# A change to a kernel

A Trainium2 kernel in Tile for eight cores. Each change is traced through the code before it is run; then its result is given, and at the end why.

## The inputs

From the reference program:

~~~python
D_MODEL = 2048
BATCH = 1
SEQ = 512
DEPTH = 1
HEAD_DIM = 128
BLOCK = 128
EPS = 1e-6
A_PATTERNS = ((128, 1), (512, 4), (2048, 16))
A_GROUPS = 3
A_HEADS_PER_GROUP = 4
A_HEADS = A_GROUPS * A_HEADS_PER_GROUP
A_OUT = A_HEADS_PER_GROUP * HEAD_DIM
B_Q_HEADS = 8
B_KV_HEADS = 2
B_WINDOW = 128
B_OUT = B_Q_HEADS * HEAD_DIM
C_HEADS = 4
C_OUT = C_HEADS * 2 * HEAD_DIM
N_MEM = 256
M_HEADS = 4
M_OUT = M_HEADS * HEAD_DIM
N_BRANCH = 4
BRANCH_WIDTHS = (A_OUT, B_OUT, C_OUT, M_OUT)
BRANCH_TOTAL = A_OUT + B_OUT + C_OUT + M_OUT
QK_A_Q, QK_A_K, QK_B_Q, QK_B_K, QK_C_Q, QK_C_K, QK_M_Q, QK_M_K = 0, 1, 2, 3, 4, 5, 6, 7
N_QK_NORMS = 8
N_LAMBDA_VECS = 4
D_IN = sum(IN_SIZES)
kernel_name = "hybrid_dilated_swa_diff_memory_gated"
_drawn_inputs = setup_float32
def setup_float32(seed: int = 0) -> dict:
    key = jax.random.key(0)
    ks = jax.random.split(key, 13)
    f = jnp.float32
    nrm = jax.random.normal
    x = nrm(ks[0], (BATCH, SEQ, D_MODEL), f)
    mem = nrm(ks[1], (BATCH, N_MEM, D_MODEL), f)
    norm_g = 1.0 + 0.02 * nrm(ks[2], (DEPTH, D_MODEL), f)
    w_in = nrm(ks[3], (DEPTH, D_MODEL, D_IN), f) * (D_MODEL ** -0.5)
    b_gate = 0.1 * nrm(ks[4], (DEPTH, N_BRANCH, D_MODEL), f)
    qk_gain = 1.0 + 0.02 * nrm(ks[5], (DEPTH, N_QK_NORMS, HEAD_DIM), f)
    sinks = 0.5 * nrm(ks[6], (DEPTH, B_Q_HEADS), f)
    lam = 0.1 * nrm(ks[7], (DEPTH, N_LAMBDA_VECS, HEAD_DIM), f)
    subln_g = 1.0 + 0.02 * nrm(ks[8], (DEPTH, 2 * HEAD_DIM), f)
    mem_norm_g = 1.0 + 0.02 * nrm(ks[9], (DEPTH, D_MODEL), f)
    w_mem_kv = nrm(ks[10], (DEPTH, D_MODEL, 2 * M_HEADS * HEAD_DIM), f) * (D_MODEL ** -0.5)
    row_scale = jnp.concatenate([jnp.full((w,), w ** -0.5, f) for w in BRANCH_WIDTHS])
    w_branch = nrm(ks[11], (DEPTH, BRANCH_TOTAL, D_MODEL), f) * row_scale[None, :, None]
    w_out = nrm(ks[12], (DEPTH, D_MODEL, D_MODEL), f) * (D_MODEL ** -0.5)
    return {"x": x, "mem": mem, "norm_g": norm_g, "w_in": w_in, "b_gate": b_gate,
            "qk_gain": qk_gain, "sinks": sinks, "lam": lam, "subln_g": subln_g,
            "mem_norm_g": mem_norm_g, "w_mem_kv": w_mem_kv, "w_branch": w_branch, "w_out": w_out}
def setup_float32(seed=0):
    import zlib
    import numpy as np
    out = dict(_drawn_inputs(seed))
    spreads = {}
    factors = {'norm_g': 5.199,
     'b_gate': 5.198,
     'qk_gain': 7.945,
     'sinks': 5.99,
     'subln_g': 8.0,
     'mem_norm_g': 8.0}
    for name, (base, spread) in spreads.items():
        noise = np.random.default_rng([zlib.crc32(name.encode()), seed]).standard_normal(out[name].shape)
        drawn = base * np.exp(spread * noise) if base else spread * noise
        out[name] = __import__('jax').numpy.asarray(drawn.astype(out[name].dtype))
    for name, factor in factors.items():
        out[name] = (out[name] * factor).astype(out[name].dtype)
    return out
def setup_inputs():
    return {k: jnp.asarray(v).astype(jnp.bfloat16) for k, v in setup_float32(0).items()}
~~~

## The kernel

This version passes the check below. Parts that the changes do not touch are left out, as marked.

~~~python
import numpy as np
import concourse.bass as bass
from concourse import mybir
from concourse.libnrt import (
    PhysicalAddress,
    get_dma_mask_from_physical,
    logical_to_physical_core_id,
)
BF = mybir.dt.bfloat16
F16 = mybir.dt.float16
F32 = mybir.dt.float32
A = mybir.AluOpType
AF = mybir.ActivationFunctionType
AX = mybir.AxisListType
GROUPS = [list(range(8))]
D = 2048
KT = 16
EPS = 1e-6
SCALE = 128.0**-0.5
LAM_INIT = 0.2
NEG = -1e30
BIG = 3e38
OFF_AQ, OFF_AK, OFF_AV = 0, 1536, 3072
OFF_BQ, OFF_BK, OFF_BV = 4608, 5632, 5888
OFF_CQ, OFF_CK, OFF_CV = 6144, 7168, 8192
OFF_MQ = 9216
OFF_ZA, OFF_ZB, OFF_ZC, OFF_ZM = 9728, 10240, 11264, 12288
OFF_G = 12800
def input_shard_spec():
    return {}
def _tables():
    q = np.arange(128)
    d4 = 4 * (q[None, :] - q[:, None])
    return np.where((d4 <= 0) & (d4 % 16 == 0), d4, NEG).astype(np.float32)
def _core_vec():
    out = np.zeros((8, 8), np.float32)
    for c in range(8):
        p = c // 2
        sl = [2.0 ** (-2 * (p + 1)), 2.0 ** -(2 * p + 1), 2.0 ** -(2 * p + 2)]
        out[c, 0:3] = sl
        out[c, 3:6] = [-v for v in sl]
    return out
def kernel(tc, ins, outs):
    import ml_dtypes
    from contextlib import ExitStack
    nc = tc.nc
    out_d = outs[0][0]
    pid = nc.partition_id()
    p = pid // 2
    s = pid % 2
    w_in = ins["w_in"][0].rearrange("(k q) c -> q k c", q=128)
    w_mem = ins["w_mem_kv"][0].rearrange("(k q) c -> q k c", q=128)
    w_br = ins["w_branch"][0].rearrange("(k q) c -> q k c", q=128)
    w_o = ins["w_out"][0].rearrange("(k q) c -> q k c", q=128)
    x_par = ins["x"][0].rearrange("(j two) d -> two j d", two=2)
    mem = ins["mem"][0]
    tab_d = nc.inline_tensor(_tables().astype(ml_dtypes.bfloat16), name="dist_tab")
    cv_d = nc.inline_tensor(_core_vec(), name="core_vec")
    with ExitStack() as st:
        cp = st.enter_context(tc.sbuf_pool(name="cp", bufs=1))
        wp = st.enter_context(tc.sbuf_pool(name="wp", bufs=1))
        tp = st.enter_context(tc.sbuf_pool(name="tp", bufs=1))
        pp = st.enter_context(tc.psum_pool(name="pp", bufs=1))
        def ps_proj(name="pj"):
            return pp.tile([128, 512], F32, name=name, tag="pj", bufs=3)
        def ps_ss(name="ss"):
            return pp.tile([128, 512], F32, name=name, tag="ss", bufs=1)
        def ps_sc(name="sc"):
            return pp.tile([128, 512], F32, name=name, tag="sc", bufs=2)
        def ps_t(name="pt", dtype=F16):
            return pp.tile([128, 8, 128], dtype, name=name, tag="pt", bufs=1)
        def ps_o(name="po"):
            return pp.tile([128, 256], F32, name=name, tag="po", bufs=1)
        def behind(ins_, first):
            tc.add_manual_dep(
                ins_.ins,
                first.ins.name,
                mybir.DependencyInfo(mybir.DependencyClass.NoSync, mybir.DependencyReason.DATA),
                reason="issue order",
            )
        chain = []
        def chained(ins_):
            if chain:
                if chain[0] is not None:
                    behind(ins_, chain[0])
                chain[0] = ins_
        def mm(*args, **kw):
            chained(nc.tensor.matmul(*args, **kw))
        def tr(*args):
            chained(nc.tensor.transpose(*args))
        vrow = cp.tile([16, 128], BF, name="vrow")
        xr = [tp.tile([128, D], BF, name=f"xr{b}", tag="xr", bufs=2) for b in range(2)]
        for b in range(2):
            for cols in (slice(0, 1024), slice(1024, 2048)):
                nc.sync.dma_start(
                    out=xr[b][:, cols],
                    in_=x_par[bass.ds(s, 1), b * 128 : b * 128 + 128, cols].rearrange("o j d -> (o j) d"),
                )
            if b == 0:
                nc.sync.dma_start(out=vrow[:], in_=ins["norm_g"][0].rearrange("(k q) -> k q", q=128))
        nc.scalar.preload_act_table_set("natural_log_exp_and_others")
        queue = []
        def stream(out, in_, depth=2):
            ins_ = nc.sync.dma_start(out=out, in_=in_).ins
            if len(queue) >= depth:
                tc.add_manual_dep(
                    ins_,
                    queue[-depth],
                    mybir.DependencyInfo(mybir.DependencyClass.Sync, mybir.DependencyReason.DATA),
                    reason="queue depth",
                )
            queue.append(ins_.name)
        def wload(name, parts):
            t = wp.tile([128, KT, 256], BF, name=name, tag="w", bufs=6)
            c = 0
            for src, off, n in parts:
                stream(t[:, :, c : c + n], src[:, :, bass.ds(off, n)])
                c += n
            return t
        wcv = wp.tile([128, KT, 256], BF, name="wcv", tag="w", bufs=6)
        for half in range(2):
            ks = slice(half * 8, half * 8 + 8)
            stream(wcv[:, ks, :], w_in[:, ks, bass.ds(OFF_CV + p * 256, 256)], depth=3)
        wck = wp.tile([128, KT, 256], BF, name="wck", tag="w", bufs=6)
        stream(wck[:], w_in[:, :, bass.ds(OFF_CK + p * 256, 256)], depth=3)
        vrow2 = cp.tile([38, 128], BF, name="vrow2")
        nc.sync.dma_start(out=vrow2[0:16, :], in_=ins["mem_norm_g"][0].rearrange("(k q) -> k q", q=128))
        nc.sync.dma_start(out=vrow2[16:24, :], in_=ins["qk_gain"][0])
        for dt in range(2):
            nc.sync.dma_start(
                out=vrow2[24 + 4 * dt : 28 + 4 * dt, :], in_=ins["b_gate"][0][:, bass.ds(pid * 256 + dt * 128, 128)]
            )
        nc.sync.dma_start(out=vrow2[32:36, :], in_=ins["lam"][0])
        nc.sync.dma_start(out=vrow2[36:38, :], in_=ins["subln_g"][0].rearrange("(k q) -> k q", q=128))
        wcq = wload("wcq", [(w_in, OFF_CQ + p * 256, 256)])
        cv = cp.tile([128, 8], F32, name="cv")
        nc.sync.dma_start(out=cv[:], in_=cv_d[bass.ds(pid, 1), :].to_broadcast([128, 8]))
        wbq = wload("wbq", [(w_in, OFF_BQ + p * 256, 256)])
        wg = {}
        wg[2] = wload("wg2", [(w_in, OFF_G + 2 * D + pid * 256, 256)])
        raw = tp.tile([128, 3072], BF, name="raw", tag="raw")
        D16 = 2 * 770 + 1026 + 128
        nc.sync.dma_start(out=raw[:, D16 : D16 + 128], in_=tab_d[:, :])
        snk16 = cp.tile([128, 2], BF, name="snk16")
        nc.sync.dma_start(out=snk16[:], in_=ins["sinks"][0:1, bass.ds(p * 2, 2)].to_broadcast([128, 2]))
        wzc = wload("wzc", [(w_in, OFF_ZC + p * 256, 256)])
        wbkv = wload("wbkv", [(w_in, OFF_BK + (p // 2) * 128, 128), (w_in, OFF_BV + (p // 2) * 128, 128)])
        from concourse.masks import make_identity
        id16 = cp.tile([128, 128], F16, name="id16")
        idb = cp.tile([128, 128], BF, name="idb")
        make_identity(nc, id16[:])
        make_identity(nc, idb[:])
        ones = cp.tile([128, 128], BF, name="ones")
        nc.vector.memset(ones[:], 1.0 / 128)
        wsrc = tp.tile([128, 512], BF, name="wsrc", tag="sq", bufs=2)
# ... lines 156 to 158 left out
        def warm(n):
            for _ in range(n):
                mm(wps[:], ones[:], wsrc[:], start=True, stop=True)
        warm(8)
        epst = cp.tile([128, 1], F32, name="epst")
        nc.vector.memset(epst[:], EPS)
        hall = cp.tile([128, 2, KT, 256], F16, name="hall")
        cm = cp.tile([128, 1024], F16, name="cm")
        co = cp.tile([128, 1024], F16, name="co")
        bm = cp.tile([128, 256], F16, name="bm")
        bkv = cp.tile([128, 4, 256], F16, name="bkv")
        mm_ = cp.tile([128, 256], F16, name="mm")
        mo = cp.tile([128, 256], F16, name="mo")
        am_x = cp.tile([128, 512], F16, name="am_x")
        ao = cp.tile([128, 512], F16, name="ao")
        rc = wp.tile([128, 8, 512], BF, name="rc")
        rb = wp.tile([128, 8, 512], BF, name="rb")
        ra = wp.tile([128, 8, 512], BF, name="ra")
        coll = ExitStack()
        cc = coll.enter_context(
            tc.collective(
                replica_groups=GROUPS,
                shared_outs=[hall[:, 1, :, :], co[:], bkv[:], mo[:], ao[:], rc[:], rb[:], ra[:]],
                sems=8,
            )
        )
        sems = list(cc.sems)
        def pair_swap(cc, recv, dst, src, ns):
            n = None
            for arm in tc.SwitchCoreId([mybir.EngineType.Pool], n=256):
                ph = int(arm) % 128
                to = logical_to_physical_core_id(arm.logical ^ 1, arm.node_id_4, trn_type="TRN2")
                pa = PhysicalAddress.from_phys(to)
                mask = get_dma_mask_from_physical(ph, to)
                n = bin(mask).count("1") if n is None else n
                assert n == bin(mask).count("1")
                cc.remote_dma(dst, src, remote_sem=recv, pid=pa.pnc, routing_id=pa.rid, dma_engine_mask=mask)
            cc.wait_inc(recv, n, acquire=[dst], expected_ns=ns)
        def quad_gather(cc, recv, dst, src, ns):
            for arm in tc.SwitchCoreId([mybir.EngineType.Pool], n=256):
                c = arm.logical % 4
                total = 0
                for d in range(4):
                    to = logical_to_physical_core_id(arm.logical - c + d, arm.node_id_4, trn_type="TRN2")
                    pa = PhysicalAddress.from_phys(to)
                    cc.remote_dma(
                        dst[:, 2 * ((c ^ d) & 1) + c // 2, :], src, remote_sem=recv, pid=pa.pnc, routing_id=pa.rid,
                        dma_engine_mask=get_dma_mask_from_physical(int(arm) % 128, to),
                    )
                    total += bin(get_dma_mask_from_physical(to, int(arm) % 128)).count("1")
                cc.wait_inc(recv, total, acquire=[dst], expected_ns=ns)
        def all_gather(cc, recv, dst, src, pat="R q f -> S q R f"):
            inc = cc.remote_dma_broadcast_einops(dst, src, remote_sem=recv, repeat=pat)
            cc.wait_inc(recv, inc, acquire=[dst])
        vt = cp.tile([128, 54], F32, name="vt")
        vq = cp.tile([128, 8], F32, name="vq")
        bg = cp.tile([128, 8], F32, name="bg")
        def row_rstd(src):
            ssq = cp.tile([128, 2], F32, name="ssq", bufs=3)
            h = tp.tile([128, D], F16, name="h", tag="h", bufs=2)
            r = cp.tile([128, 1], F32, name="r", bufs=3)
            nc.scalar.activation(h[:, 1024:2048], src[:, 1024:2048], AF.Square, accum_out=ssq[:, 0:1])
            nc.vector.tensor_tensor_reduce(
                h[:, 0:1024], src[:, 0:1024], src[:, 0:1024], 1.0, 0.0, A.mult, A.add, ssq[:, 1:2]
            )
            nc.vector.tensor_tensor(r[:], ssq[:, 0:1], ssq[:, 1:2], A.add)
            nc.scalar.activation(r[:], r[:], AF.Ln, bias=epst[:], scale=1.0 / D)
            nc.scalar.activation(r[:], r[:], AF.Exp, scale=-0.5)
            return r, h
        def scale_rows(src, rh, after=None):
            r, h = rh[0], rh[1]
            for half in range(2):
                cols = slice(half * 1024, half * 1024 + 1024)
                one = nc.vector.tensor_scalar(h[:, cols], src[:, cols], r[:], None, A.mult)
                if after is not None:
                    behind(one, after)
        def transpose_half(rh, half, g0, dst):
            h = rh[1]
            pt = pp.tile([128, 8, 128], F16, name="xt", tag="pj", bufs=3)
# ... lines 238 to 251 left out
        def norm_transpose(src, rh, goff, put, after=None):
            scale_rows(src, rh, after)
            for half in range(2):
                evac = transpose_half(rh, half, goff, put(half))
            return evac
        hown = hall[:, 0, :, :]
        last = {}
        def queued(engine, ins_):
            if engine in last:
                behind(ins_, last[engine])
            last[engine] = ins_
        vec, act = (lambda i: queued("vector", i)), (lambda i: queued("scalar", i))
        hx = [tp.tile([128, D], F16, name=f"h{b}", tag="h", bufs=2) for b in range(2)]
        ssq = [cp.tile([128, 4], F32, name=f"ssq{b}") for b in range(2)]
        rx = [cp.tile([128, 1], F32, name=f"rx{b}") for b in range(2)]
        def square_v(b, lo, hi, i, init):
            x_ap = xr[b][:, lo:hi]
            vec(nc.vector.tensor_tensor_reduce(hx[b][:, lo:hi], x_ap, x_ap, 1.0 / D, init, A.mult, A.add, ssq[b][:, i : i + 1]))
        def square_a(b, lo, hi, i):
            act(
                nc.scalar.activation(
                    hx[b][:, lo:hi], xr[b][:, lo:hi], AF.Square, scale=D**-0.5, accum_out=ssq[b][:, i : i + 1]
                )
            )
        def ssq_add(b):
            vec(nc.vector.tensor_tensor(rx[b][:], ssq[b][:, 0:1], ssq[b][:, 1:2], A.add))
        def rstd(b, rest):
            act(nc.scalar.activation(rx[b][:], ssq[b][:, 3:4], AF.Ln, bias=rest))
            act(nc.scalar.activation(rx[b][:], rx[b][:], AF.Exp, scale=-0.5))
        def scale(b):
            for half in range(2):
                cols = slice(half * 1024, half * 1024 + 1024)
                vec(nc.vector.tensor_scalar(hx[b][:, cols], xr[b][:, cols], rx[b][:], None, A.mult))
        NV = 5
        def x_transpose(b, half, vtag, vbufs, atag):
            pts = (
                pp.tile([128, NV, 128], F16, name="xtv", tag=vtag, bufs=vbufs),
                pp.tile([128, 8 - NV, 128], F16, name="xta", tag=atag, bufs=1),
            )
            for k in range(8):
                kk = half * 8 + k
                dst = pts[0][:, k, :] if k < NV else pts[1][:, k - NV, :]
                tr(dst, hx[b][:, kk * 128 : kk * 128 + 128], id16[:])
            return pts
        def evac_v(b, half, pts):
            g0 = half * 8
            vec(
                nc.vector.tensor_tensor(
                    hown[:, g0 : g0 + NV, b * 128 : b * 128 + 128], pts[0][:],
                    vt[:, g0 : g0 + NV].unsqueeze(2).to_broadcast([128, NV, 128]), A.mult,
                )
            )
        def evac_a(b, half, pts):
            for k in range(half * 8 + NV, half * 8 + 8):
                act(
                    nc.scalar.activation(
                        hown[:, k, b * 128 : b * 128 + 128], pts[1][:, k - half * 8 - NV, :], AF.Copy, scale=vt[:, k : k + 1]
                    )
                )
        psv = {}
        def v_half(b, half):
            if half == 0:
                psv[b] = ps_proj("v")
            for k in range(half * 8, half * 8 + 8):
                mm(psv[b][:, 0:256], hown[:, k, b * 128 : b * 128 + 128], wcv[:, k, :], start=k == 0, stop=k == KT - 1)
# ... lines 317 to 323 left out
        vps = pp.tile([128, 8, 128], BF, name="vps", tag="ss", bufs=1)
# ... lines 325 to 347 left out
        vps = pp.tile([128, 8, 128], BF, name="vps", tag="ss", bufs=1)
        tr(vps[:, 0, 0:38], vrow2[:], idb[0:38, 0:38])
        pair_swap(cc, sems[1], hall[:, 1, :, :], hall[:, 0, :, :], 5000)
        for b in range(2):
            nc.scalar.copy(cm[:, 512 + 256 * b : 768 + 256 * b], psv[b][:, 0:256])
# ... lines 353 to 355 left out
        tabs = cp.tile([128, 3840], F32, name="tabs")
        def distances(c, n, step, off, lim=None, unit=2):
# ... lines 358 to 366 left out
            if lim is not None:
# ... lines 368 to 370 left out
                )
        for i, lim in enumerate((None, 126)):
            distances(770 * i, 128, 1, 0, lim)
            distances(770 * i + 128, 129, 1, 0, lim)
# ... lines 375 to 380 left out
        def build_tab(dst, src, n_own, n_oth, which):
            nc.vector.tensor_scalar(tabs[:, dst : dst + n_own], raw[:, src : src + n_own], cv[:, which : which + 1], None, A.mult)
            nc.vector.tensor_scalar(
                tabs[:, dst + n_own : dst + n_own + n_oth],
                raw[:, bass.ds(1 - s + (src + n_own), n_oth)],
                cv[:, which : which + 1],
                cv[:, 3 + which : 4 + which],
                A.mult,
                A.add,
            )
        TC, TB, TA = 0, 768, 768 * 3
        def build_tabs_c():
            build_tab(TC, 0, 128, 128, 0)
            build_tab(TC + 256, 257, 256, 256, 0)
        def build_tabs_b():
            for i in range(2):
                build_tab(TB + 768 * i, 770, 128, 128, 1 + i)
                build_tab(TB + 768 * i + 256, 1027, 256, 256, 1 + i)
        def build_tabs_a():
            for u in range(2):
                build_tab(TA + 768 * u, 1540 + 513 * u, 256, 256, 0)
                nc.vector.tensor_scalar(
                    tabs[:, TA + 768 * u + 512 : TA + 768 * u + 768],
                    raw[:, 2566 : 2566 + 256],
                    cv[:, 0:1],
                    None,
                    A.mult,
                )
        snk = cp.tile([128, 2], F32, name="snk")
        nsnk = cp.tile([128, 2], F32, name="nsnk")
        nlam = cp.tile([128, 1], F32, name="nlam")
        subg = cp.tile([128, 2], F32, name="subg")
        def build_small():
# ... lines 414 to 416 left out
            prod = cp.tile([128, 2], F32, name="prod")
            parts = cp.tile([128, 4], BF, name="parts")
# ... lines 419 to 424 left out
            dots = cp.tile([128, 2], F32, name="dots")
            ed = cp.tile([128, 2], F32, name="ed")
            nc.vector.tensor_copy(dots[:], pd[:, 0:2])
            nc.vector.tensor_tensor(dots[:], dots[:], pd[:, 2:4], A.add)
            nc.scalar.activation(ed[:], dots[:], AF.Exp, scale=128.0)
            nc.vector.scalar_tensor_tensor(nlam[:], ed[:, 1:2], -LAM_INIT, ed[:, 0:1], A.add, A.subtract)
        pending = []
        def flush():
            while pending:
                pending.pop(0)()
        def proj_t(pairs, n=256, act=None):
            act = hown if act is None else act
            ps = ps_proj()
            for i, (w, c) in enumerate(pairs):
                for k in range(KT):
                    mm(
                        ps[:, i * n : i * n + n], w[:, k, c : c + 128], act[:, k, :], start=k == 0, stop=k == KT - 1
                    )
                if i == 0:
                    flush()
            return ps
        def qk_norm(ps, n, gain, dst, then=None):
            sq = tp.tile([128, 512], BF, name="sq", bufs=2)
            nc.scalar.activation(sq[:, 0:n], ps[:, 0:n], AF.Square)
            def rest():
                ss = ps_ss()
                mm(ss[:, 0:n], ones[:], sq[:, 0:n], start=True, stop=True)
                rs = tp.tile([128, 512], F32, name="rs", bufs=2)
                nc.scalar.activation(rs[:, 0:n], ss[:, 0:n], AF.Ln, bias=epst[:])
                nc.scalar.activation(rs[:, 0:n], rs[:, 0:n], AF.Exp, scale=-0.5)
                nc.vector.scalar_tensor_tensor(dst, ps[:, 0:n], gain, rs[:, 0:n], A.mult, A.mult)
                if then is not None:
                    then()
            pending.append(rest)
        def proj_v(ps_ap, w, c, n, tok):
            for k in range(KT):
                mm(ps_ap, hown[:, k, tok], w[:, k, c : c + n], start=k == 0, stop=k == KT - 1)
            flush()
        LO, HI = slice(0, 128), slice(128, 256)
        U = [bass.DynSlice(0, 128, 2), bass.DynSlice(1, 128, 2)]
        def sigmoid(dst, ps_ap, n, bias=0.0):
            th = tp.tile([128, 512], F32, name="th", tag="rs", bufs=2)
            nc.scalar.activation(th[:, 0:n], ps_ap, AF.Exp, bias=bias, scale=-1.0)
            nc.scalar.activation(th[:, 0:n], th[:, 0:n], AF.Ln, bias=1.0)
            for d, lo, hi in dst:
                nc.scalar.activation(d, th[:, lo:hi], AF.Exp, scale=-1.0)
        def silu(dst, ps_ap, n):
            sigmoid([(dst, 0, n)], ps_ap, n)
            nc.vector.tensor_tensor(dst, dst, ps_ap, A.mult)
        gate = tp.tile([128, 4, 2, 2, 256], F16, name="gate", tag="raw")
        hflat = hall[:].rearrange("q o k t -> q k o t")
        def gate_out(ps, i, dt):
            sigmoid(
                [
                    (
                        gate[:, i, dt, bass.ds(s if o == 0 else 1 - s, 1), :].rearrange("q o t -> q (o t)"),
                        o * 256,
                        o * 256 + 256,
# ... lines 483 to 486 left out
                512,
                bg[:, dt * 4 + i : dt * 4 + i + 1],
            )
        def gates(i, dts=(0, 1)):
            for dt in dts:
                ps = ps_proj()
                for k in range(KT):
                    mm(
                        ps[:], wg[i][:, k, dt * 128 : dt * 128 + 128], hflat[:, k, :, :], start=k == 0, stop=k == KT - 1
                    )
                flush()
                gate_out(ps, i, dt)
        def scores(ps_ap, q_ap, k_ap):
            mm(ps_ap, q_ap, k_ap, start=True, stop=True)
        def small(name):
            return cp.tile([128, 1], F32, name=name, bufs=4)
        def transpose_p(pr, nch, name):
            pt = ps_t("pt")
            for c in range(nch):
                tr(pt[:, c, :], pr[:, c * 128 : c * 128 + 128], id16[:])
            pts = tp.tile([128, 6, 128], F16, name=name, tag="pts", bufs=2)
            nc.vector.tensor_copy(pts[:, 0:nch, :], pt[:, 0:nch, :])
            return pts
        def finish(y, nf, send, f0, tok, gain=None):
            pt = ps_t("yt", BF)
            for c in range(nf):
                tr(pt[:, c, :], y[:, c * 128 : c * 128 + 128], idb[:])
            if gain is None:
                nc.scalar.copy(send[:, f0 : f0 + nf, tok], pt[:, 0:nf, :])
            else:
                nc.vector.tensor_tensor(
                    send[:, f0 : f0 + nf, tok], pt[:, 0:nf, :], gain.unsqueeze(2).to_broadcast([128, nf, 128]), A.mult
                )
        qc = cp.tile([128, 512], F16, name="qc")
        chain.clear()
        ps = proj_t([(wck, 0), (wck, 128)])
        qk_norm(ps, 512, vt[:, 37:38], cm[:, 0:512], lambda: pair_swap(cc, sems[0], co[:], cm[:], 3000))
        ps = proj_t([(wcq, 0), (wcq, 128)])
        qk_norm(ps, 512, vq[:, 4:5], qc[:])
        build_small()
        build_tabs_c()
        qb = cp.tile([128, 512], F16, name="qb")
        ps = proj_t([(wbq, 0), (wbq, 128)])
# ... lines 530 to 535 left out
        for tt, tok in enumerate((LO, HI)):
            ps = ps_proj()
            proj_v(ps[:, 0:256], wzc, 0, 256, tok)
            sz = tp.tile([128, 256], F32, name="sz", tag="szam", bufs=2)
# ... lines 540 to 542 left out
        sendc = cp.tile([128, 2, 256], BF, name="sendc")
        prc, rdc, amc, ptc, yos = {}, {}, {}, {}, {}
        def soft(sc_ap, n, t0, init):
            tsc = tp.tile([128, 768], F32, name="tsc", bufs=2)
            nm, den = small("nm"), small("den")
            nc.vector.tensor_tensor_reduce(
                tsc[:, 0:n], sc_ap, tabs[:, t0 : t0 + n], -1.0, init, A.add, A.min, nm[:]
            )
            pr = tp.tile([128, 768], F16, name="pr", bufs=3)
            nc.scalar.activation(pr[:, 0:n], tsc[:, 0:n], AF.Exp, bias=nm[:], scale=-1.0, accum_out=den[:])
            return pr, den, nm
        def c_scores(tt, c, sc_ap):
            nk = 128 * (tt + 1)
            q_ap = qc[:, c * 256 + tt * 128 : c * 256 + tt * 128 + 128]
            scores(sc_ap[:, 0:nk], q_ap, cm[:, c * 256 : c * 256 + nk])
            scores(sc_ap[:, nk : 2 * nk], q_ap, co[:, c * 256 : c * 256 + nk])
        def c_soft(tt, c, sc_ap):
            pr, den, _ = soft(sc_ap, 256 * (tt + 1), TC + 256 * tt, BIG)
            rd = small("rd")
            nc.vector.reciprocal(rd[:], den[:])
            prc[tt, c], rdc[tt, c] = pr, rd
        def c_mix(tt):
            n = 256 * (tt + 1)
            lr = small("lr")
            nc.vector.tensor_tensor(lr[:], rdc[tt, 1][:], nlam[:], A.mult)
            nc.vector.tensor_scalar(prc[tt, 1][:, 0:n], prc[tt, 1][:, 0:n], lr[:], None, A.mult)
            am = tp.tile([128, 512], F16, name="am", bufs=2)
            nc.vector.scalar_tensor_tensor(
                am[:, 0:n], prc[tt, 0][:, 0:n], rdc[tt, 0][:], prc[tt, 1][:, 0:n], A.mult, A.add
            )
            amc[tt] = am
        def c_values(tt):
# ... lines 575 to 580 left out
            sqc = tp.tile([128, 512], BF, name="sqc", tag="sq", bufs=2)
# ... lines 582 to 585 left out
            yo = tp.tile([128, 512], BF, name="yo", bufs=2)
            nc.vector.scalar_tensor_tensor(yo[:, 0:256], po[:], rsc[:], szc[tt][:], A.mult, A.mult)
            yos[tt] = yo
        hq = tp.tile([128, KT, 128], F16, name="hq", tag="h", bufs=2)
        nc.vector.tensor_copy(hq[:], hown[:, :, bass.ds((p % 2) * 128, 128)])
        scl, sch = ps_sc(), ps_sc()
        for c in range(2):
# ... lines 593 to 598 left out
        ps = proj_t([(wbkv, 0)], n=128, act=hq)
        for k in range(KT):
            mm(ps[:, 128:256], hq[:, k, :], wbkv[:, k, 128:256], start=k == 0, stop=k == KT - 1)
        qk_norm(ps, 128, vt[:, 35:36], bm[:, 0:128], lambda: quad_gather(cc, sems[2], bkv, bm[:], 3000))
        nc.scalar.copy(bm[:, 128:256], ps[:, 128:256])
        sch = ps_sc()
# ... lines 605 to 607 left out
        wa0 = wload("wa0", [(w_in, OFF_AK + p * 128, 128), (w_in, OFF_AV + p * 128, 128)])
        wg[1] = wload("wg1", [(w_in, OFF_G + 1 * D + pid * 256, 256)])
        sendb = cp.tile([128, 2, 256], BF, name="sendb")
        szb = []
        def zb(tt, tok):
            ps = ps_proj()
            proj_v(ps[:, 0:256], wzb, 0, 256, tok)
            sz = tp.tile([128, 256], F32, name="szb", bufs=2)
            silu(sz[:], ps[:, 0:256], 256)
            szb.append(sz)
# ... lines 618 to 623 left out
        qa = cp.tile([128, 3, 256], F16, name="qa")
        ka = cp.tile([128, 2, 256], F16, name="ka")
        va = cp.tile([128, 2, 256], F16, name="va")
        qm = cp.tile([128, 256], F16, name="qm")
        ps = ps_proj()
        for tt, tok in enumerate((LO, HI)):
            proj_v(ps[:, tt * 128 : tt * 128 + 128], wa0, 128, 128, tok)
        nc.scalar.copy(am_x[:, 256:512], ps[:, 0:256])
        c_values(1)
        wg[0] = wload("wg0", [(w_in, OFF_G + 0 * D + pid * 256, 256)])
        ps = proj_t([(wa0, 0)])
        qk_norm(ps, 256, vt[:, 33:34], am_x[:, 0:256], lambda: pair_swap(cc, sems[6], ao[:], am_x[:], 3000))
        finish(yos[0], 2, sendc, 0, LO, subg[:])
        psg = {}
        def gate_part(i, dt, k0, k1):
            if k0 == 0:
                psg[i, dt] = ps_proj()
            for k in range(k0, k1):
                mm(psg[i, dt][:], wg[i][:, k, dt * 128 : dt * 128 + 128], hflat[:, k, :, :], start=k == 0, stop=k == KT - 1)
            if k1 == KT:
                gate_out(psg[i, dt], i, dt)
        gate_part(1, 0, 0, 5)
        finish(yos[1], 2, sendc, 0, HI, subg[:])
        all_gather(cc, sems[4], rc[:], sendc[:].rearrange("q f t -> q (f t)"))
        prb, rdb, ptb = {}, {}, {}
        psb = {}
        ybs = [tp.tile([128, 256], F32, name="yb", bufs=2) for tt in range(2)]
        def b_scores(tt, hh, sc_ap):
            nk = 128 * (tt + 1)
            q_ap = qb[:, hh * 256 + tt * 128 : hh * 256 + tt * 128 + 128]
            for o in range(2):
                scores(sc_ap[:, o * nk : o * nk + nk], q_ap, bkv[:, 2 * o : 2 * o + tt + 1, 0:128])
        def b_soft(tt, hh, sc_ap):
            pr, den, nm = soft(sc_ap, 256 * (tt + 1), TB + 768 * hh + 256 * tt, nsnk[:, hh : hh + 1])
            es, rd = small("es"), small("rd")
            nc.scalar.activation(es[:], snk[:, hh : hh + 1], AF.Exp, bias=nm[:])
            nc.vector.tensor_tensor(rd[:], den[:], es[:], A.add)
            nc.vector.reciprocal(rd[:], rd[:])
            prb[tt, hh], rdb[tt, hh] = pr, rd
        def b_transpose(tt, heads):
            nch = 2 * (tt + 1)
            pt = ps_t("pt")
            for n, hh in enumerate(heads):
                for c in range(nch):
                    tr(pt[:, n * nch + c, :], prb[tt, hh][:, c * 128 : c * 128 + 128], id16[:])
            pts = tp.tile([128, 6, 128], F16, name="ptb", tag="pts", bufs=2)
            nc.vector.tensor_copy(pts[:, 0:4, :], pt[:, 0:4, :])
            for n, hh in enumerate(heads):
                ptb[tt, hh] = pts[:, n * nch : n * nch + nch, :]
        def b_values(tt, hh):
            nch = 2 * (tt + 1)
            if hh == 0:
                psb[tt] = ps_o()
            f = slice(hh * 128, hh * 128 + 128)
            for c in range(nch):
                b = c % (nch // 2) + 2 * (c // (nch // 2))
                mm(psb[tt][:, f], ptb[tt, hh][:, c, :], bkv[:, b, 128:256], start=c == 0, stop=c == nch - 1)
            if hh:
                for h2 in range(2):
                    f = slice(h2 * 128, h2 * 128 + 128)
                    nc.vector.tensor_scalar(ybs[tt][:, f], psb[tt][:, f], rdb[tt, h2][:], None, A.mult)
        def b_finish(tt, tok):
            yo = tp.tile([128, 256], BF, name="yob", tag="am", bufs=2)
            nc.vector.tensor_tensor(yo[:], ybs[tt][:], szb[tt][:], A.mult)
            finish(yo, 2, sendb, 0, tok)
# ... lines 689 to 691 left out
            b_scores(0, hh, scl[:, hh * 256 : hh * 256 + 256])
        b_scores(1, 0, sch)
        for hh in range(2):
            b_soft(0, hh, scl[:, hh * 256 : hh * 256 + 256])
        b_soft(1, 0, sch[:])
        gate_part(1, 0, 5, 16)
        b_transpose(0, (0, 1))
        sch = ps_sc()
        b_scores(1, 1, sch)
        b_soft(1, 1, sch[:])
        gate_part(1, 1, 0, 3)
        b_values(0, 0)
        b_values(0, 1)
        b_transpose(1, (0,))
        gate_part(1, 1, 3, 6)
        b_values(1, 0)
        b_transpose(1, (1,))
        b_finish(0, LO)
        gate_part(1, 1, 6, 11)
        b_values(1, 1)
        gate_part(1, 1, 11, 16)
        b_finish(1, HI)
        all_gather(cc, sems[5], rb[:], sendb[:].rearrange("q f t -> q (f t)"))
        chain.clear()
        wa2 = wload("wa2", [(w_in, OFF_AQ + p * 128, 128), (w_in, OFF_AQ + 512 + p * 128, 128)])
        memr = tp.tile([128, D], BF, name="memr", tag="xr", bufs=2)
        stream(memr[:], mem[bass.ds(s * 128, 128), :])
        wmem = wload("wmem", [(w_mem, p * 128, 128), (w_mem, 512 + p * 128, 128)])
        ps = proj_t([(wa1, 0), (wa1, 128)])
        qk_norm(ps, 512, vt[:, 33:34], ka[:].rearrange("q g t -> q (g t)"))
        wg[3] = wload("wg3", [(w_in, OFF_G + 3 * D + pid * 256, 256)])
        gates(0)
        wa3 = wload("wa3", [(w_in, OFF_AQ + 1024 + p * 128, 128), (w_in, OFF_MQ + p * 128, 128)])
        memT = cp.tile([128, KT, 128], F16, name="memT")
        norm_transpose(memr, row_rstd(memr), 16, lambda half: memT[:, half * 8 : half * 8 + 8, :])
        ps = proj_t([(wa2, 0), (wa2, 128)])
        qk_norm(ps, 512, vq[:, 0:1], qa[:, 0:2, :].rearrange("q g t -> q (g t)"))
        wa4 = wload("wa4", [(w_in, OFF_AV + 512 + p * 128, 128), (w_in, OFF_AV + 1024 + p * 128, 128)])
        ps = proj_t([(wmem, 0)], n=128, act=memT)
        for k in range(KT):
            mm(ps[:, 128:256], memT[:, k, :], wmem[:, k, 128:256], start=k == 0, stop=k == KT - 1)
        qk_norm(ps, 128, vt[:, 39:40], mm_[:, 0:128], lambda: pair_swap(cc, sems[3], mo[:], mm_[:], 3000))
        nc.scalar.copy(mm_[:, 128:256], ps[:, 128:256])
        wzam = wload("wzam", [(w_in, OFF_ZA + p * 128, 128), (w_in, OFF_ZM + p * 128, 128)])
        wbr = wp.tile([128, 24, 256], BF, name="wbr")
        stream(wbr[:], w_br[:, :, bass.ds(pid * 256, 256)])
        wo = wp.tile([128, KT, 256], BF, name="wo")
        stream(wo[:], w_o[:, :, bass.ds(pid * 256, 256)])
        xres = cp.tile([128, 4, 256], BF, name="xres")
        for t4 in range(4):
            nc.sync.dma_start(
                out=xres[:, t4, :],
                in_=x_par[t4 // 2, (t4 % 2) * 128 : (t4 % 2) * 128 + 128, bass.ds(pid * 256, 256)],
            )
        gates(3, (0,))
        chain.clear()
        chain.append(None)
        ps3 = ps_proj()
        for i in range(2):
            for k in range(KT):
                mm(ps3[:, i * 256 : i * 256 + 256], wa3[:, k, i * 128 : i * 128 + 128], hown[:, k, :], start=k == 0, stop=k == KT - 1)
        flush()
        sq3 = tp.tile([128, 512], BF, name="sq3", tag="sq", bufs=2)
        nc.scalar.activation(sq3[:], ps3[:], AF.Square)
        def av(u):
            ps = ps_proj()
            for k in range(KT):
                mm(ps[:, 0:256], hown[:, k, U[u]], wa4[:, k, :], start=k == 0, stop=k == KT - 1)
            nc.scalar.copy(va[:, u, :], ps[:, 0:256])
        av(0)
        ss3 = ps_ss()
        mm(ss3[:], ones[:], sq3[:], start=True, stop=True)
        rs3 = tp.tile([128, 512], F32, name="rs3", tag="rs", bufs=2)
        nc.scalar.activation(rs3[:], ss3[:], AF.Ln, bias=epst[:])
        nc.scalar.activation(rs3[:], rs3[:], AF.Exp, scale=-0.5)
        nc.vector.scalar_tensor_tensor(qa[:, 2, :], ps3[:, 0:256], vq[:, 0:1], rs3[:, 0:256], A.mult, A.mult)
        nc.vector.scalar_tensor_tensor(qm[:], ps3[:, 256:512], vq[:, 6:7], rs3[:, 256:512], A.mult, A.mult)
        av(1)
        senda = cp.tile([128, 2, 256], BF, name="senda")
        szam, prs, rds, yos = {}, {}, {}, {}
        def zam(u):
            psz = ps_proj()
            for k in range(KT):
                mm(psz[:, 0:256], hown[:, k, U[u]], wzam[:, k, :], start=k == 0, stop=k == KT - 1)
            szam[u] = tp.tile([128, 256], F32, name="szam", bufs=2)
            silu(szam[u][:], psz[:, 0:256], 256)
        def softmax_am(u):
            sc = ps_sc()
            mm(sc[:, 0:256], qa[:, 0, U[u]], am_x[:, 0:256], start=True, stop=True)
            mm(sc[:, 256:512], qa[:, 0, U[u]], ao[:, 0:256], start=True, stop=True)
            sc2 = ps_sc()
            mm(sc2[:, 0:128], qa[:, 1, U[u]], ka[:, 0, U[u]], start=True, stop=True)
            mm(sc2[:, 128:256], qa[:, 2, U[u]], ka[:, 1, U[u]], start=True, stop=True)
            mm(sc2[:, 256:384], qm[:, U[u]], mm_[:, 0:128], start=True, stop=True)
            mm(sc2[:, 384:512], qm[:, U[u]], mo[:, 0:128], start=True, stop=True)
            tsc = tp.tile([128, 768], F32, name="tsc", bufs=2)
            t0 = TA + 768 * u
            nm1, nm, nmm = small("nm1"), small("nm"), small("nmm")
            nc.vector.tensor_tensor_reduce(
                tsc[:, 0:512], sc[:], tabs[:, t0 : t0 + 512], -1.0, BIG, A.add, A.min, nm1[:]
            )
            nc.vector.tensor_tensor_reduce(
                tsc[:, 512:768], sc2[:, 0:256], tabs[:, t0 + 512 : t0 + 768], -1.0, nm1[:], A.add, A.min, nm[:]
            )
            nc.vector.tensor_reduce(nmm[:], sc2[:, 256:512], AX.X, A.max, negate=True)
            pr = tp.tile([128, 1024], F16, name="pram", tag="xr", bufs=2)
            den, rd = cp.tile([128, 2], F32, name="den2", bufs=2), cp.tile([128, 2], F32, name="rd2", bufs=2)
# ... lines 799 to 802 left out
        def transpose_am(u):
            pt = ps_t("pt")
            for c in range(8):
                tr(pt[:, c, :], prs[u][:, c * 128 : c * 128 + 128], id16[:])
            pts = tp.tile([128, 8, 128], F16, name="ptam", tag="h", bufs=2)
            nc.vector.tensor_copy(pts[:, 0:4, :], pt[:, 0:4, :])
            nc.scalar.copy(pts[:, 4:8, :], pt[:, 4:8, :])
            prs[u] = pts
        def values_am(u):
            po = ps_o()
            vs = [am_x[:, 256:384], am_x[:, 384:512], ao[:, 256:384], ao[:, 384:512], va[:, u, 0:128], va[:, u, 128:256]]
            for c in range(6):
                mm(po[:, 0:128], prs[u][:, c, :], vs[c], start=c == 0, stop=c == 5)
            mm(po[:, 128:256], prs[u][:, 6, :], mm_[:, 128:256], start=True, stop=False)
            mm(po[:, 128:256], prs[u][:, 7, :], mo[:, 128:256], start=False, stop=True)
            yo = tp.tile([128, 512], BF, name="yo", bufs=2)
            for i in range(2):
                f = slice(i * 128, i * 128 + 128)
                nc.vector.scalar_tensor_tensor(yo[:, f], po[:, f], rds[u][:, i : i + 1], szam[u][:, f], A.mult, A.mult)
            yos[u] = yo
        def send_am(u):
            pt = ps_t("yt", BF)
            for c in range(2):
                tr(pt[:, c, :], yos[u][:, c * 128 : c * 128 + 128], idb[:])
            nc.scalar.copy(senda[:, 0:2, U[u]], pt[:, 0:2, :])
        softmax_am(0)
        gate_part(3, 1, 0, 5)
        zam(0)
        transpose_am(0)
        softmax_am(1)
        zam(1)
        values_am(0)
        gate_part(3, 1, 5, 7)
        transpose_am(1)
        gate_part(3, 1, 7, 9)
        send_am(0)
        values_am(1)
        gate_part(3, 1, 9, 12)
        send_am(1)
        all_gather(cc, sems[7], ra[:], senda[:].rearrange("q f t -> q (f t)"))
        coll.close()
        gate_part(3, 1, 12, 16)
        chain.clear()
        pieces = [(0, 0, 256), (1, 0, 128), (1, 128, 128)]
        mra = wp.tile([128, 8, 512], BF, name="mra", tag="w", bufs=6)
        mrb = wp.tile([128, 2, 8, 256], BF, name="mrb", tag="w", bufs=6)
        mr = [mra[:], mrb[:, 0], mrb[:, 1]]
        orv = [wp.tile([128, 2, 8, 256], BF, name=f"orv{o}", tag="w", bufs=6) for o in range(2)]
        coll2 = ExitStack()
        c2 = coll2.enter_context(
            tc.collective(
                replica_groups=GROUPS,
                shared_outs=mr + [orv[t // 2][:, t % 2, :, :] for t in range(4)],
                sems=7,
            )
        )
        sems2 = list(c2.sems)
        def e_tiles(i):
            res = []
            for q in range(4):
                if i == 0:
                    res.append((q, ra, q, 0))
                elif i == 3:
                    res.append((20 + q, ra, q, 1))
                else:
                    base, r = (4, rb) if i == 1 else (12, rc)
                    res += [(base + 2 * q, r, q, 0), (base + 2 * q + 1, r, q, 1)]
            return res
        accs = {}
        def branch(pc, i):
            o, t0, nt = pieces[pc]
            ps = ps_proj()
            et = e_tiles(i)
            for dt in range(2):
                for j, (kt, r, q, f) in enumerate(et):
                    mm(
                        ps[:, dt * nt : dt * nt + nt],
                        wbr[:, kt, dt * 128 : dt * 128 + 128],
                        r[:, 2 * q + o, f * 256 + t0 : f * 256 + t0 + nt],
                        start=j == 0,
                        stop=j == len(et) - 1,
                    )
            if pc not in accs:
                accs[pc] = tp.tile([128, 2, 256], F32, name="acc", tag="xr", bufs=2)[:, :, 0:nt]
                m = accs[pc]
            else:
                m = tp.tile([128, 2, 256], F32, name="m", tag="rs", bufs=2)[:, :, 0:nt]
            acc = accs[pc]
            nc.vector.tensor_tensor(
                m, gate[:, i, :, o, t0 : t0 + nt], ps[:, 0 : 2 * nt].rearrange("q (d t) -> q d t", d=2), A.mult
            )
            if i == 3:
                mb = tp.tile([128, 2 * nt], BF, name="mb", tag="h", bufs=2)
                nc.vector.tensor_tensor(mb[:].rearrange("q (d t) -> q d t", d=2), acc, m, A.add)
                all_gather(c2, sems2[pc], mr[pc], mb[:])
            elif m is not acc:
                nc.vector.tensor_tensor(acc, acc, m, A.add)
        for pc, i in [(0, 2), (0, 1), (1, 2), (0, 0), (0, 3), (1, 1), (1, 0), (1, 3), (2, 2), (2, 1), (2, 0), (2, 3)]:
            branch(pc, i)
        out_par = out_d.rearrange("(j two) d -> two j d", two=2)
        for t4 in range(4):
            o, b = t4 // 2, t4 % 2
            pc, t0 = (0, b * 128) if o == 0 else (1 + b, 0)
            nt = pieces[pc][2]
            ps = ps_proj()
            for r in range(8):
                for dt in range(2):
                    mm(
                        ps[:, 0:256],
                        mr[pc][:, r, dt * nt + t0 : dt * nt + t0 + 128],
                        wo[:, 2 * r + dt, :],
                        start=r == 0 and dt == 0,
                        stop=r == 7 and dt == 1,
                    )
            ob = orv[o][:, b, 0, :]
            nc.vector.tensor_tensor(ob, ps[:, 0:256], xres[:, t4, :], A.add)
            recv = sems2[3 + t4]
            for arm in tc.SwitchCoreId([mybir.EngineType.Pool, mybir.EngineType.SP], n=256):
                rank = arm.logical % 8
                first = arm.logical - rank
                def phys(r):
                    return logical_to_physical_core_id(first + r, arm.node_id_4, trn_type="TRN2")
                to = phys(0)
                pa = PhysicalAddress.from_phys(to)
                if rank:
                    c2.remote_dma(
                        orv[o][:, b, rank, :], ob, remote_sem=recv, pid=pa.pnc, routing_id=pa.rid,
                        dma_engine_mask=get_dma_mask_from_physical(int(arm) % 128, to),
                    )
                else:
                    total = sum(bin(get_dma_mask_from_physical(phys(r), to)).count("1") for r in range(1, 8))
                    c2.wait_inc(recv, total, acquire=[orv[o][:, b, 1:8, :]])
                    nc.sync.dma_start(
                        out=out_par[o, b * 128 : b * 128 + 128, :],
                        in_=orv[o][:, b, :, :].rearrange("q r c -> q (r c)"),
                    )
        coll2.close()
~~~

## The check

Each version is built for the chip and then run in the instruction-level simulator with its race detector on. The run must end, and the outputs must be finite and agree with the reference within bounds. A version can fail by a data race, a semaphore race, a deadlock, NaN or inf, wrong values, a read of memory that it has not written, or a refusal by the build. The simulator fills memory that was never written with NaN and refuses most reads of bytes that still belong to an earlier tile. Tile gives a tile its slot at its first write; tiles of one tag take their slots in the order in which the code first writes them, while other ready work may be reordered; a deadlock over slots is found when the kernel is built. The race detector takes semaphore waits and drains, with what follows from them, as order. Queue order serves between TensorE's matmuls and transposes, except in the row-tile case below; on another engine it does not order a compute instruction's write after an earlier compute instruction's read, whatever the distance. It also counts as data races, when nothing orders them, two engines on one PSUM bank and 32-partition quadrant, reads included; two matmuls from different row tiles of one tiling mode into one bank and quadrant; and two Pool instructions in which different Q7 cores both read or both write the same 16 partitions, the cores being counted from each operand's start partition. A wait on an engine's compute instruction covers its earlier compute instructions. Most reads of SBUF or PSUM bytes last written under another tensor's name are refused, padding included.

## Change 1, to the kernel above

~~~diff
--- before.py
+++ after.py
@@ -51,7 +51,7 @@
     w_in = ins["w_in"][0].rearrange("(k q) c -> q k c", q=128)
     w_mem = ins["w_mem_kv"][0].rearrange("(k q) c -> q k c", q=128)
     w_br = ins["w_branch"][0].rearrange("(k q) c -> q k c", q=128)
-    w_o = ins["w_out"][0].rearrange("(k q) c -> q k c", q=128)
+    w_o = ins["w_out"][0].rearrange("(k q) (h c) -> q k h c", q=128, h=2)
     x_par = ins["x"][0].rearrange("(j two) d -> two j d", two=2)
     mem = ins["mem"][0]
     tab_d = nc.inline_tensor(_tables().astype(ml_dtypes.bfloat16), name="dist_tab")
@@ -736,12 +736,14 @@
         wbr = wp.tile([128, 24, 256], BF, name="wbr")
         stream(wbr[:], w_br[:, :, bass.ds(pid * 256, 256)])
         wo = wp.tile([128, KT, 256], BF, name="wo")
-        stream(wo[:], w_o[:, :, bass.ds(pid * 256, 256)])
-        xres = cp.tile([128, 4, 256], BF, name="xres")
+        for h in range(2):
+            stream(wo[:, :, h * 128 : h * 128 + 128], w_o[:, :, h, bass.ds(pid * 128, 128)])
+        xres = cp.tile([128, 4, 2, 128], BF, name="xres")
+        x_half = ins["x"][0].rearrange("(j two) (h c) -> two j h c", two=2, h=2)
         for t4 in range(4):
             nc.sync.dma_start(
-                out=xres[:, t4, :],
-                in_=x_par[t4 // 2, (t4 % 2) * 128 : (t4 % 2) * 128 + 128, bass.ds(pid * 256, 256)],
+                out=xres[:, t4, :, :],
+                in_=x_half[t4 // 2, (t4 % 2) * 128 : (t4 % 2) * 128 + 128, :, bass.ds(pid * 128, 128)],
             )
         gates(3, (0,))
         chain.clear()
@@ -847,13 +849,13 @@
         mra = wp.tile([128, 8, 512], BF, name="mra", tag="w", bufs=6)
         mrb = wp.tile([128, 2, 8, 256], BF, name="mrb", tag="w", bufs=6)
         mr = [mra[:], mrb[:, 0], mrb[:, 1]]
-        orv = [wp.tile([128, 2, 8, 256], BF, name=f"orv{o}", tag="w", bufs=6) for o in range(2)]
+        orv = [wp.tile([128, 2, 2, 8, 128], BF, name=f"orv{o}", tag="w", bufs=6) for o in range(2)]
         coll2 = ExitStack()
         c2 = coll2.enter_context(
             tc.collective(
                 replica_groups=GROUPS,
-                shared_outs=mr + [orv[t // 2][:, t % 2, :, :] for t in range(4)],
-                sems=7,
+                shared_outs=mr + [orv[t // 2][:, t % 2] for t in range(4)],
+                sems=8,
             )
         )
         sems2 = list(c2.sems)
@@ -900,7 +902,7 @@
         for pc, i in [(0, 2), (0, 1), (1, 2), (0, 0), (0, 3), (1, 1), (1, 0), (1, 3), (2, 2), (2, 1), (2, 0), (2, 3)]:
             branch(pc, i)
         out_par = out_d.rearrange("(j two) d -> two j d", two=2)
-        for t4 in range(4):
+        for n, (t4, h0, nh) in enumerate([(0, 0, 2), (1, 0, 2), (2, 0, 2), (3, 0, 1), (3, 1, 1)]):
             o, b = t4 // 2, t4 % 2
             pc, t0 = (0, b * 128) if o == 0 else (1 + b, 0)
             nt = pieces[pc][2]
@@ -908,15 +910,18 @@
             for r in range(8):
                 for dt in range(2):
                     mm(
-                        ps[:, 0:256],
+                        ps[:, 0 : 128 * nh],
                         mr[pc][:, r, dt * nt + t0 : dt * nt + t0 + 128],
-                        wo[:, 2 * r + dt, :],
+                        wo[:, 2 * r + dt, h0 * 128 : (h0 + nh) * 128],
                         start=r == 0 and dt == 0,
                         stop=r == 7 and dt == 1,
                     )
-            ob = orv[o][:, b, 0, :]
-            nc.vector.tensor_tensor(ob, ps[:, 0:256], xres[:, t4, :], A.add)
-            recv = sems2[3 + t4]
+            hs = slice(h0, h0 + nh)
+            ob = orv[o][:, b, hs, 0, :]
+            nc.vector.tensor_tensor(
+                ob, ps[:, 0 : 128 * nh].rearrange("q (h c) -> q h c", h=nh), xres[:, t4, hs, :], A.add
+            )
+            recv = sems2[3 + n]
             for arm in tc.SwitchCoreId([mybir.EngineType.Pool, mybir.EngineType.SP], n=256):
                 rank = arm.logical % 8
                 first = arm.logical - rank
@@ -926,14 +931,14 @@
                 pa = PhysicalAddress.from_phys(to)
                 if rank:
                     c2.remote_dma(
-                        orv[o][:, b, rank, :], ob, remote_sem=recv, pid=pa.pnc, routing_id=pa.rid,
+                        orv[o][:, b, hs, rank, :], ob, remote_sem=recv, pid=pa.pnc, routing_id=pa.rid,
                         dma_engine_mask=get_dma_mask_from_physical(int(arm) % 128, to),
                     )
                 else:
                     total = sum(bin(get_dma_mask_from_physical(phys(r), to)).count("1") for r in range(1, 8))
-                    c2.wait_inc(recv, total, acquire=[orv[o][:, b, 1:8, :]])
+                    c2.wait_inc(recv, total, acquire=[orv[o][:, b, hs, 1:8, :]])
                     nc.sync.dma_start(
-                        out=out_par[o, b * 128 : b * 128 + 128, :],
-                        in_=orv[o][:, b, :, :].rearrange("q r c -> q (r c)"),
+                        out=out_par[o, b * 128 : b * 128 + 128, h0 * 1024 : (h0 + nh) * 1024],
+                        in_=orv[o][:, b, hs].rearrange("q h r c -> q (h r c)"),
                     )
         coll2.close()
~~~

### Trace

1. The hunks, in order.
   - `w_o` becomes a 4-D DRAM view `q k h c` with h=2, c=1024.
   - `wo` ([128, 16, 256] BF) is loaded by two `stream` calls of 128 columns each. `xres` becomes [128, 4, 2, 128], loaded from the new view `x_half`.
   - `orv[o]` becomes [128, 2, 2, 8, 128] (b, h, rank, c), still tag "w". `shared_outs` lists `orv[t // 2][:, t % 2]`, and `sems` goes from 7 to 8.
   - The last loop has five trips `(t4, h0, nh)`, the last tile being split by h. The matmul covers `128 * nh` columns of a "pj" bank.
   - `ob` becomes `orv[o][:, b, hs, 0, :]`, and the add takes 3-D operands. `recv` is `sems2[3 + n]`.
   - Remote destination, acquire range and output DMA follow the new layout.

2. Weight columns. For h=0 on core pid, `wo[:, k, 0:128]` gets `w_out[k*128+q, pid*128 + c]`; for h=1, `wo[:, k, 128:256]` gets column `1024 + pid*128 + c`. At pid 7 the h=1 columns are 1920..2047, inside 2048. The two writes cover all 256 columns of every k, so no matmul reads unwritten bytes. Each DMA has 128 × 16 = 2048 runs of 256 bytes over 16 engines, about 128 each. The Trainium skill (DMA: Bandwidth & Descriptors) puts the HWDGE limit at 65,535 per engine. This closes.

3. Does the extra `stream` form a cycle? With depth 2, the h=0 load waits on the entry two back, the second part of `wzam`; the h=1 load waits on `wbr`. Both are earlier DMAs, and neither waits on anything later. No `stream` call follows. There is no cycle.

4. Residual. `x_half[t4 // 2, rows, :, ds(pid*128, 128)]` is [128, 2, 128], matching `xres[:, t4, :, :]`. Element (h, c) is x column `h*1024 + pid*128 + c`, the same column as the weight half. Row parity and block are as in `x_par`. The 2048 bytes per partition are unchanged.

5. Contraction rows. `w_br` still uses `pid*256`, so mixed features of rank r are `r*256 + dt*128 + q`, and `wo` row block `2*r + dt` is the same set of rows. Only the output columns were redistributed, so the product remains right.

6. Sizes. `orv[o]` is 2·2·8·128·2 = 8192 bytes per partition, equal to the old 2·8·256·2 and to a "w" slot of 16·256·2 = 8192. The number of "w" tiles is unchanged, so slot rotation is unchanged.

7. The loop by hand.
   - n=0: t4=0, o=0, b=0, pc=0, t0=0, nt=256. The lhsT is `mr[0][:, r, dt*256 : dt*256+128]`, rhs `wo[:, 2r+dt, 0:256]`, output `ps[:, 0:256]`.
   - n=2: t4=2, o=1, b=0, pc=1, t0=0, nt=128; lhsT `mr[1][:, r, dt*128 : dt*128+128]`, width 256.
   - n=3: t4=3, o=1, b=1, pc=2, h0=0, nh=1; rhs columns 0:128, output `ps[:, 0:128]`.
   - n=4: same pc, h0=1, nh=1; rhs columns 128:256, into a fresh `ps[:, 0:128]`.
   
   Each trip is one accumulation group in its own bank, with start on r=0, dt=0 and stop on r=7, dt=1. Five "pj" tiles over three slots means n=3 takes a slot after n=0's add has read it. That add depends on n=0's own matmuls and `xres`, and on nothing from a later trip, so the slot frees.

8. The add. `ps[:, 0:128*nh]` viewed as [128, nh, 128], `xres[:, t4, hs, :]` and `ob` all have shape [128, nh, 128]; `hs` keeps the h dimension when nh=1. One input is in PSUM and one in SBUF, within the PSUM page's limit of one PSUM tensor input for VectorE. The output is bf16 in SBUF at an even address. Later dims step inside the partition, which the SBUF page requires. Legal.

9. Semaphores. `sems2[0..2]` serve the `mr` gathers and n=0..4 uses `sems2[3..7]`; index 7 is the last of eight. Each receives one DMA from each of ranks 1..7 and one wait of `total`. The two halves of t4=3 use `sems2[6]` and `sems2[7]`, so an increment for one half cannot satisfy the other's wait. The increment is the popcount of the engine mask and both ends compute it from the same pair of cores. The halved or stepped free dims leave that count alone.

10. Do the strided remote writes collide? For nh=2, rank r writes element offsets `r*128..r*128+127` and `1024 + r*128..` inside block b. Ranks 1..7 are disjoint byte for byte, and slot 0 belongs to the local add. Only the enclosing intervals interleave; no byte is shared. Source and destination both are [128, nh, 128]. Each run is 256 bytes, below the 512-byte line-rate size. The DMA page warns there of read-modify-write; it lists this under speed, and the Trainium skill does not say whether neighbouring bytes are exposed. The last two trips write contiguous 256-byte pieces per rank, also disjoint.

11. Split tile on rank 0. Trip n=3 reads `orv[1][:, 1, 0:1]`, elements 0..1023 of that block; trip n=4 adds into and receives elements 1024..2047. The acquire `[hs, 1:8, :]` plus the local slot 0 covers every byte that each output DMA reads. Late writes for h=1 do not touch the h=0 bytes being read. Both pieces lie in the shared out `orv[1][:, 1]`. An acquire of part of a shared out under two semaphores is new in form, but the semaphores and bytes are separate.

12. Output. `q h r c -> q (h r c)` places rank r's piece at `h*1024 + r*128 + c`, the weight columns of step 2. For nh=2 it writes 0:2048; for n=3, 0:1024; for n=4, 1024:2048. The regions are disjoint and the output is completely covered.

13. Cross-core waiting. Ranks 1..7 only send in this loop and wait for nothing from it; rank 0 waits on n in order, and each send depends on its own add and on `mr`. The extra trip adds one more such wait, without a cycle. The new loop names `h`, `n`, `hs`, `nh` replace nothing that a later closure reads: the helpers that use `h` or `n` bind their own.

14. Weighing. Columns, shapes, slots, counts and order all close. The riskiest new access is the two-run remote write to `orv[o][:, b, hs, rank, :]` while rank 0 writes slot 0 of the same block; the rank index gives disjoint bytes, and `c2.wait_inc(recv, total, acquire=[orv[o][:, b, hs, 1:8, :]])` orders the output read. What is left is how the builder treats strided remote destinations and the twice-used shared out. The forecast is a pass.

Verdict before the run: it passes the check (chance of passing: 87 in 100).

### Result

The version was refused by the build.

~~~text
AssertionError: expected contiguous dims after the partition dim: ap=[[4096, 128], [1024, 2], [1, 128]]
~~~

## Trying a fix

The build rejects an access pattern of 128 partitions stepped by 4096, then two runs of 128 elements, 1024 apart. `orv[o]` holds 2·2·8·128 = 4096 elements per partition, and one h holds 8·128 = 1024. With `hs` = 0:2, both `orv[o][:, b, hs, rank, :]` and its source `ob` have exactly this pattern. The changed layout with h outside rank set it off: before, each rank's piece was one run of 256. The message does not say which operand was tested; both need mending. A repair must give `c2.remote_dma` one run per partition on both sides. Moving h inside rank would scatter the split tile's ranges and output reads, so one send per h is better. Two sends then raise `recv` twice, so `total` must grow by `nh`; the acquire is listed per h too.

~~~diff
--- before.py
+++ after.py
@@ -931,11 +931,12 @@
                 pa = PhysicalAddress.from_phys(to)
                 if rank:
-                    c2.remote_dma(
-                        orv[o][:, b, hs, rank, :], ob, remote_sem=recv, pid=pa.pnc, routing_id=pa.rid,
-                        dma_engine_mask=get_dma_mask_from_physical(int(arm) % 128, to),
-                    )
+                    for h in range(h0, h0 + nh):
+                        c2.remote_dma(
+                            orv[o][:, b, h, rank, :], orv[o][:, b, h, 0, :], remote_sem=recv, pid=pa.pnc, routing_id=pa.rid,
+                            dma_engine_mask=get_dma_mask_from_physical(int(arm) % 128, to),
+                        )
                 else:
-                    total = sum(bin(get_dma_mask_from_physical(phys(r), to)).count("1") for r in range(1, 8))
-                    c2.wait_inc(recv, total, acquire=[orv[o][:, b, hs, 1:8, :]])
+                    total = nh * sum(bin(get_dma_mask_from_physical(phys(r), to)).count("1") for r in range(1, 8))
+                    c2.wait_inc(recv, total, acquire=[orv[o][:, b, h, 1:8, :] for h in range(h0, h0 + nh)])
                     nc.sync.dma_start(
                         out=out_par[o, b * 128 : b * 128 + 128, h0 * 1024 : (h0 + nh) * 1024],
~~~

Every remote source and destination becomes 128 contiguous elements per partition, and each acquired range 7·128 contiguous elements. Ranks 1..7 each send `nh` times and rank 0 awaits `nh` times the old sum, so the full count still means that both halves landed. No tile grows. The new risks are the doubled count on one semaphore and some rule on the 256-byte pieces or the output DMA that the refusal hid. A pass is the likelier outcome. Chance of passing: 84 in 100.

The patched version passed the check.

The run confirms that the patch cures the fault for the check; on a chip the patched version was not run. It keeps the column split and gives up only the single send for both halves. "both need mending" is not proven: both operands changed together, and the message names neither. The acquire listed per h was not tested alone, so its need is not shown. The doubled `total` belongs with the doubled sends.

## Why change 1 failed

The rule that decides the case is stated only in the message: the tested pattern must be contiguous after the partition dim. That it was tested as an operand of `c2.remote_dma` follows from the code and the run: the patched version's vector add still writes the same two-run `ob`, and the acquired range has longer runs. The old piece passed because the dims indexed away, `b` and `rank`, both lay outside one unbroken run.

On a chip. The build refuses this version, so no program exists and nothing reaches a chip.

The trace in hindsight. Step 10 stopped short, and step 14 forecast wrongly. Step 10 described the operand exactly, "Source and destination both are [128, nh, 128]", but asked only whether bytes collide and how long each run is. No step before 14 asked whether a remote send takes a pattern with a gap; step 8 tested legality for the vector add only. The claim in step 14 that the shapes close is therefore false for the send. Step 14 named "how the builder treats strided remote destinations" as remaining and still forecast a pass.

The printed code offered a hint, not the rule: the printed `remote_dma` sends pass slices such as `hall[:, 1, :, :]`, `dst[:, 2 * ((c ^ d) & 1) + c // 2, :]` and the old `orv[o][:, b, rank, :]`, each a single run per partition. The new send was the first with a gap.

Step 13 is also loose: "rank 0 waits on n in order" fits the output DMAs, since `wait_inc` by default only declares a count, and later accesses to the acquired buffers, here those DMAs, wait for it. Its conclusion of no cycle stands.

To carry over. When a new layout or slice changes what `remote_dma` sends, write out the [step, count] pairs of source and destination and look for a gap after the partition dim. One run per partition on both sides passed here; the run does not show which side the build tests. If a send is split and the parts raise one semaphore, recount the announced total by the number of sends.
